# A change to a kernel

A Trainium2 kernel in Tile for eight cores. Each change is traced through the code before it is run; then its result is given, and at the end why.

## The inputs

From the reference program:

~~~python
D_MODEL = 2048
BATCH = 1
SEQ = 256
DEPTH = 1
GRID_W = 64
CTX_LEN = 256
N_MOD = 9
D_FF = 5504
A_HEADS = 8
A_HEAD_DIM = 128
A_DIM = A_HEADS * A_HEAD_DIM
A_CHUNK = 128
ROWS_PER_CHUNK = A_CHUNK // GRID_W
SSD_HEADS = 16
SSD_HEAD_DIM = 64
SSD_DIM = SSD_HEADS * SSD_HEAD_DIM
SSD_GROUPS = 2
SSD_HPG = SSD_HEADS // SSD_GROUPS
SSD_STATE = 128
SSD_CHUNK = 128
CONV_W = 5
XBC_DIM = SSD_DIM + 2 * SSD_GROUPS * SSD_STATE
MIX_DIM = A_DIM + SSD_DIM
IN_COLS = 2 * A_DIM + SSD_DIM + XBC_DIM + 2 * SSD_HEADS
EPS = 1e-6
kernel_name = 'hybrid_gmlp_ssd_macaron_prefix_block'
_first_inputs = setup_float32
_narrow_inputs = setup_float32
~~~

The reference program's inputs, by name, type and shape, before any split over the cores:

~~~text
x: bfloat16 [1, 256, 2048]
c: bfloat16 [1, 2048]
ctx: bfloat16 [1, 256, 2048]
c_ctx: bfloat16 [2048]
w_mod: bfloat16 [1, 2048, 18432]
b_mod: bfloat16 [1, 18432]
norm_ffn1: bfloat16 [1, 2048]
ffn1_w_gate: bfloat16 [1, 2048, 5504]
ffn1_w_up: bfloat16 [1, 2048, 5504]
ffn1_w_down: bfloat16 [1, 5504, 2048]
norm_mix: bfloat16 [1, 2048]
w_in: bfloat16 [1, 2048, 4640]
conv_w: bfloat16 [1, 5, 1536]
conv_b: bfloat16 [1, 1536]
dt_bias: bfloat16 [1, 2, 16]
a_log: bfloat16 [1, 2, 16]
d_skip: bfloat16 [1, 16]
ssd_norm_g: bfloat16 [1, 1024]
gmlp_norm_g: bfloat16 [1, 1024]
gmlp_norm_b: bfloat16 [1, 1024]
gmlp_w_s: bfloat16 [1, 8, 128, 128]
gmlp_b_s: bfloat16 [1, 8, 128]
w_out: bfloat16 [1, 2048, 2048]
norm_ffn2: bfloat16 [1, 2048]
ffn2_w_gate: bfloat16 [1, 2048, 5504]
ffn2_w_up: bfloat16 [1, 2048, 5504]
ffn2_w_down: bfloat16 [1, 5504, 2048]
norm_final: bfloat16 [2048]
~~~

## The kernel

This version passes the check below. Parts that the changes do not touch are left out, as marked.

~~~python
from contextlib import ExitStack
import concourse.bass as bass
import concourse.tile as tile
from concourse import mybir
BF = mybir.dt.bfloat16
U16 = mybir.dt.uint16
F32 = mybir.dt.float32
AF = mybir.ActivationFunctionType
OP = mybir.AluOpType
AX = mybir.AxisListType
ALL = ("core_a", "core_b", "hbm")
EPS = 1e-6
D = 2048
FF = 688
NSEM = 40
def input_shard_spec():
    return {
        "x": (None, None, ALL),
        "ctx": (None, None, ALL),
        "norm_ffn1": (None, ALL),
        "norm_mix": (None, ALL),
        "norm_ffn2": (None, ALL),
        "norm_final": (ALL,),
        "ffn1_w_gate": (None, None, ALL),
        "ffn1_w_up": (None, None, ALL),
        "ffn1_w_down": (None, ALL, None),
        "ffn2_w_gate": (None, None, ALL),
        "ffn2_w_up": (None, None, ALL),
        "ffn2_w_down": (None, None, ALL),
        "dt_bias": (None, None, ALL),
        "a_log": (None, None, ALL),
        "d_skip": (None, ALL),
        "ssd_norm_g": (None, ALL),
        "gmlp_norm_g": (None, ALL),
        "gmlp_norm_b": (None, ALL),
        "gmlp_w_s": (None, ALL, None, None),
        "gmlp_b_s": (None, ALL, None),
        "w_out": (None, None, ALL),
    }
def kernel(tc, ins, outs):
    nc = tc.nc
    with (
        tc.sbuf_pool(name="sb", bufs=1) as sb,
        tc.sbuf_pool(name="dn", bufs=1) as dn,
        tc.psum_pool(name="ps", bufs=1) as ps,
    ):
        with tc.manual_schedule(), ExitStack() as stack:
            _body(tc, nc, ins, outs[0], sb, ps, dn, stack)
def _body(tc, nc, ins, out, sb, ps, dn, stack):
    V, S, G, T, Y = nc.vector, nc.scalar, nc.gpsimd, nc.tensor, nc.sync
    def t(shape, dtype, name, **kw):
        return sb.tile(shape, dtype, name=name, **kw)
    doff = [0]
    def td(shape, dtype, name):
        n = 1
        for z in shape[1:]:
            n *= z
        n = (n * (2 if dtype == BF else 4) + 31) // 32 * 32
        o = doff[0]
        doff[0] += n
        assert doff[0] <= 24576, (name, doff[0])
        return dn.tile(shape, dtype, name=name, offset=o)
    def keep_warm(n, src, tag="tr"):
        pw = ps.tile([128, 256], F32, name="warm", tag=tag, bufs=2 if tag == "tr" else 4)
        for _ in range(n):
            T.matmul(pw[:], idb[:], src, start=True, stop=True)
    def pmm(shape=(128, 512), dtype=F32, name="mm"):
        return ps.tile(list(shape), dtype, name=name, tag="mm", bufs=4)
    def psm(shape, dtype=F32, name="sm"):
        return ps.tile(list(shape), dtype, name=name, tag="sm", bufs=2)
    def ptr(shape, dtype=BF, name="tr"):
        return ps.tile(list(shape), dtype, name=name, tag="tr", bufs=2)
    SS0 = [t([128, 8, 2], F32, f"SS0{w}") for w in range(2)]
    H = [t([128, 8, 516], BF, f"H{j}") for j in range(2)]
    RS = [[t([128, 8, 256 + 4 * h], BF, f"RS{h}{j}") for j in range(2)] for h in range(2)]
    XG = [[H[j][:, :, 258:514] for j in range(2)], [H[j][:, :, 0:256] for j in range(2)]]
    SSQ = [t([128, 8, 2], F32, f"SSQ{h}") for h in range(2)]
    SH3 = t([128, 8, 4], BF, "SH3")
    SH6 = t([128, 8, 4], BF, "SH6")
    CG = t([128, 8, 64], BF, "CG")
    VST = t([128, 8, 4], F32, "VST")
    SSG = t([128, 8, 2], F32, "SSG")
    SSQ2 = t([128, 8, 2], F32, "SSQ2")
    shared = [*SS0, *H, *RS[0], *RS[1], *SSQ, SH3, SH6, CG, VST, SSG, SSQ2]
    A2 = [H[0][:, :, 0:256], H[0][:, :, 258:514], H[1][:, :, 0:256], H[1][:, :, 258:514], RS[0][0][:], RS[0][1][:]]
    AO, SO = RS[0]
    BG = RS[0][1][:, :, 0:128]
    X2G = [RS[1][0][:, :, 0:256], RS[1][1][:, :, 0:256]]
    FIN = RS[1]
    cc = stack.enter_context(tc.collective(replica_groups=[list(range(8))], shared_outs=[z[:] for z in shared], sems=NSEM))
    chain = []
    def dep(a, b):
        tc.add_manual_dep(a.ins, b.ins.name, mybir.DependencyInfo(mybir.DependencyClass.Sync, mybir.DependencyReason.DATA), reason="order")
    def ld(out_, in_, after=None, lag=3):
        i = Y.dma_start(out=out_, in_=in_)
        if len(chain) >= lag:
            dep(i, chain[-lag])
        if after is not None:
            dep(i, after)
        chain.append(i)
        return i
    def ld3(dst, src, n, after=None):
        step = 16 // n
        for k in range(0, 16, step):
            ld(dst[:, k : k + step], src[:, k : k + step], after)
    stA = t([128, 8, 256], BF, "stA", tag="snd", bufs=2)
    stB = t([128, 8, 256], BF, "stB", tag="snd", bufs=2)
    xtok = stA[:, 0:4, :]
    crow = t([32, 128], BF, "crow")
    prow = t([64, 128], BF, "prow")
    V.memset(prow[:], 0.0)
    wrm = t([128, 16], F32, "wrm")
    V.memset(wrm[:], 0.0)
    S.dma_start(out=xtok[:, 0:2, :], in_=ins["x"][0].rearrange("(b p) d -> p b d", p=128))
    pid = Y.partition_id()
    G.dma_start(out=crow[0:16, :], in_=ins["c"][0].rearrange("(k p) -> k p", p=128))
    G.dma_start(out=crow[16:32, :], in_=ins["c_ctx"].rearrange("(k p) -> k p", p=128))
    S.activation(wrm[:], wrm[:], AF.Silu)
    gate1 = t([128, 16, FF], BF, "gate1", tag="gate")
    up1 = t([128, 16, FF], BF, "up1", tag="up")
    gv1 = ins["ffn1_w_gate"][0].rearrange("(kb p) n -> p kb n", p=128)
    alg = t([128, 4], BF, "alg")
    pidg = G.partition_id()
    pidv = V.partition_id()
    pidt = T.partition_id()
    quart = pidt % 4
    bm = ins["b_mod"][0].rearrange("(k n) -> k n", k=9)
    wmv = ins["w_mod"][0].rearrange("(kb p) n -> p kb n", p=128)
    def load_wmod(k, after=None, halves=None):
        if halves is not None:
            for q in range(2):
                ld(halves[q], wmv[:, 8 * q : 8 * q + 8, bass.ds(pid * 256 + k * 2048, 256)], after)
            return halves
        wm = sb.tile([128, 16, 256], BF, name=f"wm{k}", tag="wm", bufs=2)
        ld3(wm, wmv[:, :, bass.ds(pid * 256 + k * 2048, 256)], 2, after)
        return wm
    wm = {}
# ... lines 138 to 143 left out
    def load_w(wt, src, part=None, after=None):
        for a, b in ((0, 344), (344, FF)) if part is None else (((0, 344), (344, FF))[part],):
            ld3(wt[:, :, a:b], src[:, :, a:b], 4, after)
    idf = t([128, 128], F32, "idf")
    onf = t([128, 128], F32, "onf")
    LE = t([128, 128], F32, "LE")
    GE = t([128, 128], F32, "GE")
    LT = t([128, 128], F32, "LT")
    GT = t([128, 128], F32, "GT")
# ... lines 153 to 156 left out
    G.affine_select(out=idf[:], in_=idf[:], compare_op=OP.not_equal, fill=1.0, base=0, pattern=[[-1, 128]], channel_multiplier=1)
# ... lines 158 to 163 left out
    def late_params():
        for i, nme in ((1, "norm_mix"), (2, "norm_ffn2")):
            G.dma_start(out=prw2[2 * i : 2 * i + 2, :], in_=ins[nme][0].rearrange("(j p) -> j p", p=128))
        G.dma_start(out=prw2[6:7, :], in_=ins["ssd_norm_g"][:, :])
        G.dma_start(out=prw2[7:8, :], in_=ins["gmlp_norm_g"][:, :])
        G.dma_start(out=prw2[8:9, :], in_=ins["gmlp_norm_b"][:, :])
        grp = pidg // 4
        coff = [pidg * 128, grp * 128 + 1024, grp * 128 + 1280]
        for i in range(3):
            G.dma_start(out=prw2[10 + 6 * i : 15 + 6 * i, :], in_=ins["conv_w"][0][:, bass.ds(coff[i], 128)])
            G.dma_start(out=prw2[15 + 6 * i : 16 + 6 * i, :], in_=ins["conv_b"][:, bass.ds(coff[i], 128)])
        for h in range(2):
            G.dma_start(out=dsk[64 * h : 64 * h + 64, :], in_=ins["d_skip"][:, h : h + 1].partition_broadcast(64))
        G.dma_start(out=dtb[:], in_=ins["dt_bias"][0].rearrange("a b -> (a b)").partition_broadcast(128))
        G.dma_start(out=gfin[:], in_=ins["norm_final"][:].partition_broadcast(128))
        G.dma_start(out=wsr[:], in_=ins["gmlp_w_s"][0, 0])
        G.dma_start(out=bsr[:], in_=ins["gmlp_b_s"][0, 0].partition_broadcast(128))
# ... lines 181 to 189 left out
    if True:
        nsem = [0]
        def bcast(dst, src, pattern="R p f -> S p R f", a2a=False):
            sem = cc.sems[nsem[0]]
            nsem[0] += 1
            kw = {"rearrange": pattern} if a2a else {"repeat": pattern}
            inc = cc.remote_dma_broadcast_einops(dst, src, remote_sem=sem, **kw)
            cc.wait_inc(sem, inc, acquire=[dst])
        def rstd_cols(dst, src_sum, n, scale):
            G.tensor_scalar(dst, src_sum, scale, EPS, op0=OP.mult, op1=OP.add)
            G.tensor_tensor(out=dst, in0=dst, in1=mhalf[:, 0:n], op=OP.pow)
        ssq0 = t([128, 4], F32, "ssq0")
        junk = t([128, 256], F32, "junk")
        def stream_stats(w):
            for i in range(2 * w, 2 * w + 2):
                q_ = S.activation(junk[:], xtok[:, i, :], AF.Square, accum_out=ssq0[:, i : i + 1])
            bcast(SS0[w][:], ssq0[:, 2 * w : 2 * w + 2])
            return q_
        def stream_cols(w):
            p_ = ptr([128, 2, 256])
            for j in range(2):
                for i in range(2):
                    T.transpose(p_[:, j, i * 128 : i * 128 + 128], xtok[:, 2 * w + i, j * 128 : j * 128 + 128], idb[:])
            V.tensor_copy(xT[:, :, 256 * w : 256 * w + 256], p_[:])
        ssq_done = stream_stats(0)
        for j in range(2):
            G.dma_start(out=prow[9 * j : 9 * j + 9, :], in_=bm[:, bass.ds(pidg * 256 + j * 128, 128)])
        wm[0] = load_wmod(0, ssq_done)
        ld3(gate1[:, :, 0:256], gv1[:, :, 0:256], 2)
        xT = t([128, 2, 512], BF, "xT")
        xnT = stB[:, 0:4, :].rearrange("p (j a) b -> p j (a b)", j=2)
        xn = stA[:, 4:8, :]
# ... lines 222 to 228 left out
        def early_columns():
            p_ = ptr([128, 64])
            T.transpose(p_[:], prow[:], idb[0:64, 0:64])
            V.tensor_copy(pcol[:, 0:20], p_[:, 0:20])
        bmc = pcol[:, 0:18].rearrange("p (j k) -> p k j", j=2)
        modc = t([128, 9, 2, 2], F32, "modc")
        def mod_done(k, pm):
            V.tensor_tensor(out=modc[:, k], in0=pm[:], in1=bmc[:, k, :].unsqueeze(2).to_broadcast([128, 2, 2]), op=OP.add)
        def mod_cols(k, mid=None, new=None, late=False, between=None):
            pm = (new or psm)([128, 2, 2])
            for j in range(2):
                if j and between is not None:
                    between()
                for kb in range(16):
                    w_ = wm[k][kb // 8][:, kb % 8, :] if isinstance(wm[k], list) else wm[k][:, kb, :]
                    T.matmul(pm[:, j, :], w_[:, j * 128 : j * 128 + 128], cT[:, kb, :], start=kb == 0, stop=kb == 15)
            if mid is not None:
# ... lines 246 to 250 left out
        def scale_cols(i, k):
            V.tensor_scalar(Ac[:, i], modc[:, k], 1.0, None, op0=OP.add)
            g = pcol[:, 18 + 2 * i : 20 + 2 * i]
            V.tensor_tensor(out=Ac[:, i], in0=Ac[:, i], in1=g.unsqueeze(2).to_broadcast([128, 2, 2]), op=OP.mult)
        rc0 = t([128, 4], F32, "rc0")
        def normalise(w):
            rs0 = t([128, 2], F32, "rs0", bufs=2)
            V.tensor_reduce(out=rs0[:], in_=SS0[w][:].rearrange("p r f -> p f r"), axis=AX.X, op=OP.add)
            rstd_cols(rc0[:, 2 * w : 2 * w + 2], rs0[:], 2, 1.0 / D)
            for i in range(2 * w, 2 * w + 2):
                V.tensor_scalar(xn[:, i, :], xtok[:, i, :], rc0[:, i : i + 1], None, op0=OP.mult)
            p_ = ptr([128, 2, 256])
            for j in range(2):
                for i in range(2):
                    T.transpose(p_[:, j, i * 128 : i * 128 + 128], xn[:, 2 * w + i, j * 128 : j * 128 + 128], idb[:])
            return p_
        px = normalise(0)
        mod_cols(1, early_columns)
        scale_cols(0, 1)
        pm0 = [pmm([128, 2]) for _ in range(2)]
        for q in range(2):
            for j in range(2):
                for kb in range(8 * q, 8 * q + 8):
                    T.matmul(pm0[j][:], wm[0][:, kb, j * 128 : j * 128 + 128], cT[:, kb, :], start=kb == 0, stop=kb == 15)
        for j in range(2):
            V.tensor_tensor(out=modc[:, 0, j], in0=pm0[j][:], in1=bmc[:, 0, j : j + 1].to_broadcast([128, 2]), op=OP.add)
        hs = [[stB[:, 4 + 2 * w + j, :] for j in range(2)] for w in range(2)]
        def modulate(w, src):
            for j in range(2):
                i = V.tensor_scalar(hs[w][j], src[j], Ac[:, 0, j, w : w + 1], modc[:, 0, j, w : w + 1], op0=OP.mult, op1=OP.add)
                bcast(XG[1 - w][j], hs[w][j])
            return i
        hw = modulate(0, [px[:, j, :] for j in range(2)])
        keep_warm(13, xT[:, 0, 0:256])
        S.activation(negA[:], alg[:], AF.Exp)
        V.tensor_scalar(negA[:], negA[:], -1.0, None, op0=OP.mult)
        S.activation(wrm[:, 1:2], wrm[:, 0:1], AF.Silu)
        ld(xtok[:, 2:4, :], ins["ctx"][0].rearrange("(b p) d -> p b d", p=128), hw)
        stream_stats(1)
        ld3(up1[:, :, 0:256], uv1[:, :, 0:256], 2, hw)
        ld3(gate1[:, :, 256:FF], gv1[:, :, 256:FF], 2)
        ld3(up1[:, :, 256:FF], uv1[:, :, 256:FF], 2)
        def tail_pack(gt, ut, nm):
            tl = t([128, 16, 112], BF, nm, tag="tailw")
            G.memset(tl[:, :, 48:64], 0.0)
            G.tensor_copy(tl[:, :, 0:48], gt[:, :, 640:688])
            G.tensor_copy(tl[:, :, 64:112], ut[:, :, 640:688])
            return tl
        act1 = t([128, 5, 512], BF, "act1")
        act1t = t([128, 512], BF, "act1t")
        G.memset(act1t[32:64, :], 0.0)
        G.memset(act1t[64:128, :], 0.0)
        def act1_of(f):
            return act1[:, f, :] if f < 5 else act1t[:]
        def kblocks():
            return [(j, R) for j in range(2) for R in range(8)]
        HS = [slice(256, 512), slice(0, 256)]
        HW = [1, 0]
        def glu1(h, f, gs, us, n):
            sg = t([128, 256], F32, "sg", tag="k2", bufs=2)
            S.activation(sg[0:n, :], gs, AF.Silu)
            V.tensor_tensor(out=act1_of(f)[0:n, HS[h]], in0=us, in1=sg[0:n, :], op=OP.mult)
        def gu1_pair(h):
            pq4 = [pmm([128, 256]) for _ in range(4)]
            for i, wt in enumerate((gate1, up1)):
                ko = [[(j, R) for R in range(8)] for j in range(2)] if i == 0 else [[(j, R) for R in range(4 * q, 4 * q + 4) for j in range(2)] for q in range(2)]
                for q in range(2):
                    for f in range(2):
                        for n, (j, R) in enumerate(ko[q]):
                            T.matmul(pq4[2 * f + i][:], wt[:, 2 * R + j, f * 128 : f * 128 + 128], XG[h][j][:, R, :], start=q == 0 and n == 0, stop=q == 1 and n == 7)
            for f in range(2):
                glu1(h, f, pq4[2 * f][:], pq4[2 * f + 1][:], 128)
        def gu1_f(h, f, mid=None):
            pg, pu = pmm([128, 256]), pmm([128, 256])
            for wt, pp in ((gate1, pg), (up1, pu)):
                if wt is up1 and mid is not None:
                    mid()
                for n, (j, R) in enumerate(kblocks()):
                    T.matmul(pp[:], wt[:, 2 * R + j, f * 128 : f * 128 + 128], XG[h][j][:, R, :], start=n == 0, stop=n == 15)
            glu1(h, f, pg[:], pu[:], 128)
        def gu1_trio(h, mid):
            pl = [[pmm([128, 256]) for _ in range(3)], None]
            for i, wt in enumerate((gate1, up1)):
                if i:
                    pl[1] = [psm([128, 256]), psm([128, 256]), pmm([128, 256])]
                for q in range(2):
                    for f in range(2, 5):
                        for n, (j, R) in enumerate((j, R) for R in range(4 * q, 4 * q + 4) for j in range(2)):
                            T.matmul(pl[i][f - 2][:], wt[:, 2 * R + j, f * 128 : f * 128 + 128], XG[h][j][:, R, :], start=q == 0 and n == 0, stop=q == 1 and n == 7)
                        if i and q:
                            glu1(h, f, pl[0][f - 2][:], pl[1][f - 2][:], 128)
                if i == 0:
                    mid()
        def gu1_tail(h):
            pt = pmm([128, 256])
            for n, (j, R) in enumerate(kblocks()):
                T.matmul(pt[0:112, :], tail1[:, 2 * R + j, :], XG[h][j][:, R, :], start=n == 0, stop=n == 15)
            glu1(h, 5, pt[0:48, :], pt[64:112, :], 48)
        doff[0] = 0
        d1 = td([128, 6, D], BF, "d1")
        G.memset(d1[32:64, 5, :], 0.0)
        G.memset(d1[64:128, 5, :], 0.0)
        doff[0] = 0
        gu1_pair(1)
        stream_cols(1)
        def context_input():
            pcx = normalise(1)
            V.tensor_copy(xnT[:, :, 256:512], pcx[:])
            return modulate(1, [xnT[:, j, 256:512] for j in range(2)])
        mids = []
        gu1_trio(1, lambda: mids.append(context_input()))
        tail1 = tail_pack(gate1, up1, "tail1")
        late_params()
        gu1_tail(1)
        dv1 = ins["ffn1_w_down"][0]
        for f in range(5):
            ld(d1[:, f, :], dv1[f * 128 : f * 128 + 128, :], mids[0])
        ld(d1[0:48, 5, :], dv1[640:688, :])
        wm[2] = load_wmod(2)
        wm[4] = load_wmod(4)
        wiv = ins["w_in"][0].rearrange("(kb p) n -> p kb n", p=128)
        grpy = pid // 4
        wv = t([128, 16, 132], BF, "wv")
        wdt = t([128, 16, 32], BF, "wdt")
        wi = t([128, 5, 16, 128], BF, "wi")
        IXS, IB, IC, IZ, IU = range(5)
        o1, o2, o3 = 2048, 3072, 4608
        ld(wdt[:], wiv[:, :, o3 : o3 + 32])
        ld3(wv[:, :, 0:128], wiv[:, :, bass.ds(pid * 128 + 1024, 128)], 2)
        ld3(wi[:, IB], wiv[:, :, bass.ds(grpy * 128 + (o2 + 1024), 128)], 2)
        gate2 = t([128, 16, FF], BF, "gate2", tag="gate")
        up2 = t([128, 16, FF], BF, "up2", tag="up")
        def later_columns():
            p_ = ptr([128, 64])
            T.transpose(p_[:], prw2[:], idb[0:64, 0:64])
            V.tensor_copy(pcol[:, 20:46], p_[:, 2:28])
            for i in range(3):
                for tap in range(5):
                    G.tensor_scalar(cdg[:, i, tap, :], idf[:], pcol[:, 28 + 6 * i + tap : 29 + 6 * i + tap], None, op0=OP.mult)
            V.tensor_copy(dskf[:], dsk[:])
            V.tensor_scalar(ddg[:], idb[:], dskf[:], None, op0=OP.mult)
            p_ = ptr([128, 128])
            T.transpose(p_[:], wsr[:], idb[:])
            V.tensor_copy(wsT[:], p_[:])
        def spatial_bias():
            pw = psm([128, 128])
            T.matmul(pw[:], onb[:], wsT[:], start=True, stop=True)
            V.scalar_tensor_tensor(T2[:], pw[:], pcol[:, 26:27], bsr[:], op0=OP.mult, op1=OP.add)
        cdg = t([128, 3, 5, 128], BF, "cdg")
        dskf = t([128, 1], F32, "dskf")
        ddg = t([128, 128], BF, "ddg")
        wsT = t([128, 128], BF, "wsT")
        T2 = t([128, 128], F32, "T2")
        G2 = t([128, 2, 2], F32, "G2")
        x1 = [[t([128, 256], F32, f"x1_{h}{j}") for j in range(2)] for h in range(2)]
        sq = [[None, None], [None, None]]
        def down1(h, j):
            snd = t([128, 8, 256], BF, "snd", bufs=2)
            for s2 in range(4):
                if j == 0 and s2 == 0:
                    pds = [pmm([128, 256]) for _ in range(2)]
                    last = 4 if h == 0 else 5
                    early = [f for f in range(6) if f != last]
                    for f, q in [(f, q) for q in range(2) for f in early] + [(last, 0), (last, 1)]:
                        T.matmul(pds[q][:], d1[:, f, 256 * q : 256 * q + 128], act1_of(f)[:, HS[h]], start=f == 0, stop=f == last)
                    V.tensor_copy(snd[:, 0, :], pds[0][:])
                    S.copy(snd[:, 1, :], pds[1][:])
                    continue
                pd = pmm([128, 2, 256])
                for q in range(2):
                    blk = 2 * (2 * s2 + q) + j
                    for f in range(6):
                        T.matmul(pd[:, q, :], d1[:, f, blk * 128 : blk * 128 + 128], act1_of(f)[:, HS[h]], start=f == 0, stop=f == 5)
                if s2 % 2 == 0:
                    V.tensor_copy(snd[:, 2 * s2 : 2 * s2 + 2, :], pd[:])
                else:
                    i_ = S.copy(snd[:, 2 * s2 : 2 * s2 + 2, :], pd[:])
            bcast(RS[h][j][:, :, 0:256], snd[:], "R p S f -> S p R f", a2a=True)
            return i_
        def resid1(h, j):
            w = HW[h]
            pr = t([128, 256], F32, "rsum", tag="k1", bufs=4)
            V.tensor_reduce(out=pr[:], in_=RS[h][j][:, :, 0:256].rearrange("p r f -> p f r"), axis=AX.X, op=OP.add)
            V.scalar_tensor_tensor(x1[h][j][:], pr[:], G2[:, j, w : w + 1], xT[:, j, HS[h]], op0=OP.mult, op1=OP.add)
            xg = t([128, 256], BF, "xg", bufs=2)
            V.tensor_scalar(xg[:], x1[h][j][:], Ac[:, 1, j, w : w + 1], None, op0=OP.mult)
            bcast(XG[h][j], xg[:])
            sq[h][j] = t([128, 256], BF, f"sq_{h}{j}", tag=f"sq{j}")
            S.activation(sq[h][j][:], x1[h][j][:], AF.Square)
        def resid1b(h):
            pq = psm([128, 2])
            for tb in range(2):
                for j in range(2):
                    T.matmul(pq[:, tb : tb + 1], sq[h][j][:, tb * 128 : tb * 128 + 128], onb[:, 0:1], start=j == 0, stop=j == 1)
            sqs = t([128, 2], F32, "sqs", bufs=2)
            i = V.tensor_copy(sqs[:], pq[:])
            bcast(SSQ[h][:], sqs[:])
            return i
        gu1_pair(0)
        down1(1, 0)
        down1(1, 1)
        mod_cols(2)
        wm[3] = load_wmod(3)
        mod_cols(4)
        ld3(wi[:, IC], wiv[:, :, bass.ds(grpy * 128 + (o2 + 1280), 128)], 2)
        ld3(wi[:, IXS], wiv[:, :, bass.ds(pid * 128 + o2, 128)], 2)
        wm[5] = load_wmod(5)
        ld3(wi[:, IU], wiv[:, :, bass.ds(pid * 128, 128)], 2)
        ld3(wi[:, IZ], wiv[:, :, bass.ds(pid * 128 + o1, 128)], 2)
        later_columns()
        scale_cols(1, 4)
        V.tensor_scalar(G2[:], modc[:, 2], 0.5, None, op0=OP.mult)
        resid1(1, 0)
        resid1(1, 1)
        gu1_f(0, 2)
        spatial_bias()
        for d_ in range(2):
            V.tensor_copy(wv[:, :, 128 + 2 * d_ : 130 + 2 * d_], wdt[:, :, bass.ds(pidv * 2 + 16 * d_, 2)])
        wm[7] = load_wmod(7, halves=[RS[1][q][:, :, 0:256] for q in range(2)])
        def shift3():
            mod_cols(3)
            s3 = t([128, 4], BF, "s3")
            V.tensor_copy(s3[:], modc[:, 3].rearrange("p j w -> p (j w)"))
            bcast(SH3[:], s3[:])
        gu1_f(0, 3, shift3)
        def row_diag(rc, n, nm):
            dg = t([128, n, 128], F32, "dg" + nm, tag="k2" if n > 2 else "k1", bufs=2 if n > 2 else 4)
            for i in range(n):
                V.tensor_scalar(dg[:, i, :], idf[:], rc[:, i : i + 1], None, op0=OP.mult)
            return dg
        def row_bcast(dg, n, outs_):
            pb_ = psm([128, n, 128])
            for i in range(n):
                T.matmul(pb_[:, i, :], onf[:], dg[:, i, :], start=True, stop=True)
            for o, sc in outs_:
                if sc is V:
                    V.tensor_copy(o, pb_[:].rearrange("p a b -> p (a b)"))
                elif sc is None:
                    S.copy(o, pb_[:].rearrange("p a b -> p (a b)"))
                else:
                    S.activation(o, pb_[:].rearrange("p a b -> p (a b)"), AF.Copy, scale=sc)
        def sum_cores(src, n, nm):
            o = t([128, n], F32, nm)
            V.tensor_reduce(out=o[:], in_=src.rearrange("p r f -> p f r"), axis=AX.X, op=OP.add)
            return o
        rcol = [None, None]
        rball = t([128, 512], F32, "rball")
        def mixstats(h):
            sm_ = sum_cores(SSQ[h][:], 2, f"ssum{h}")
            rcol[h] = t([128, 2], F32, f"rcol{h}")
            rstd_cols(rcol[h][:], sm_[:], 2, 1.0 / D)
        def mixrow(h, dg):
            row_bcast(dg, 2, [(rball[:, 256 * HW[h] : 256 * HW[h] + 256], None if h else V)])
        resid1b(1)
        gu1_tail(0)
# ... lines 506 to 512 left out
        def shift_cols(i):
            pb = psm([128, 2])
            for n, (j, R) in enumerate(kblocks()):
                T.matmul(pb[:], wi[:, i, 2 * R + j, :], SH3[:, R, 2 * j : 2 * j + 2], start=n == 0, stop=n == 15)
            V.tensor_copy(bwi[:, i, :], pb[:])
        for j in range(2):
            V.tensor_copy(H[j][:, :, 256:258], SH3[:, :, 2 * j : 2 * j + 2])
        shift_cols(IB)
        shift_cols(IC)
        bv = t([128, 132], F32, "bv")
        bdc = t([128, 4], F32, "bdc")
        pb = psm([128, 4])
        for n, (j, R) in enumerate(kblocks()):
            T.matmul(pb[:], SH3[:, R, 2 * j + 1 : 2 * j + 2].to_broadcast([128, 128]), wv[:, 2 * R + j, 128:132], start=n == 0, stop=n == 15)
        V.tensor_tensor(out=bdc[:], in0=pb[:], in1=dtb[:], op=OP.add)
        pb = psm([128, 132])
        for n, (j, R) in enumerate(kblocks()):
            T.matmul(pb[:], SH3[:, R, 2 * j : 2 * j + 1].to_broadcast([128, 128]), wv[:, 2 * R + j, :], start=n == 0, stop=n == 15)
        V.tensor_copy(bv[:], pb[:])
        V.tensor_tensor(out=bv[:, 128:132], in0=bv[:, 128:132], in1=dtb[:], op=OP.add)
        shift_cols(IXS)
        sent = down1(0, 1)
        load_w(gate2, gv2, 1, sent)
        resid1(0, 0)
        def proj(i):
            pp = ps.tile([128, 257], F32, name="pz", tag="tr", bufs=2) if i == IZ else pmm([128, 257])
            for n, (j, R) in enumerate(kblocks()):
                T.matmul(pp[:], wi[:, i, 2 * R + j, :], H[j][:, R, 0:257], start=n == 0, stop=n == 15)
            V.tensor_copy(bwi[:, i, 0:1], pp[:, 256:257])
            return pp
        def proj_half(pp, i, w):
            for n, (j, R) in enumerate(kblocks()):
                T.matmul(pp[:, 256 * w : 256 * w + 256], wi[:, i, 2 * R + j, :], XG[1 - w][j][:, R, :], start=n == 0, stop=n == 15)
        def group_slice(i, n, off):
            pp = ps.tile([128, n], F32, name="grp", tag="tr", bufs=2)
            for m, (j, R) in enumerate(kblocks()):
                T.matmul(pp[:], wi[:, i, 2 * R + j, :], H[j][:, R, bass.ds(off, n)], start=m == 0, stop=m == 15)
            return pp
        def group_send(pp, i, n, dst, copy):
            o = t([128, n], BF, f"grp{i}")
            i_ = copy(o[:], pp[:])
            bcast(dst, o[:])
            return i_
        def grouped(src):
            return src[:, bass.ds((pidv // 4) * 4, 4), :]
        def pad(src, i):
            tmp = t([128, 256], F32, "ctmp", bufs=2)
            V.tensor_tensor(out=tmp[:].rearrange("p (q n) -> p q n", q=4), in0=grouped(src), in1=rball[:, 0:256].rearrange("p (q n) -> p q n", q=4), op=OP.mult)
            pt_ = t([128, 2, 260], BF, "cpad", bufs=2)
            G.memset(pt_[:, 0, 0:2], 0.0)
            G.memset(pt_[:, 0, 258:260], 0.0)
            V.tensor_scalar(pt_[:, 0, 2:258], tmp[:], bwi[:, i, 0:1], None, op0=OP.add)
            return pt_
        def pad2(pp, i):
            tmp = t([128, 512], F32, "ctmp2", tag="k2", bufs=2)
            if i == IB:
                V.tensor_tensor(out=tmp[:].rearrange("p (q n) -> p q n", q=4), in0=grouped(pp), in1=rball[:].rearrange("p (q n) -> p q n", q=4), op=OP.mult)
            else:
                V.tensor_tensor(out=tmp[:], in0=pp[:], in1=rball[:], op=OP.mult)
            pt_ = t([128, 2, 260], BF, "cpad", bufs=2)
            G.memset(pt_[:, :, 0:2], 0.0)
            G.memset(pt_[:, :, 258:260], 0.0)
            if i == IXS:
                S.activation(pt_[:, 0, 2:258], tmp[:, 0:256], AF.Identity, bias=bwi[:, i, 0:1])
            else:
                V.tensor_scalar(pt_[:, 0, 2:258], tmp[:, 0:256], bwi[:, i, 0:1], None, op0=OP.add)
            V.tensor_scalar(pt_[:, 1, 2:258], tmp[:, 256:512], bwi[:, i, 1:2], None, op0=OP.add)
            return pt_
        def conv(pt_, i):
            pc = pmm([128, 256])
            for tap in range(5):
                T.matmul(pc[:], cdg[:, i, tap, :], pt_[:, 0, tap : tap + 256], start=tap == 0, stop=tap == 4)
            return pc
        def conv2(pt_, i):
            pc = pmm([128, 512])
            for tap in range(5):
                T.matmul(pc[:].rearrange("p (w n) -> p w n", w=2), cdg[:, i, tap, :], pt_[:, :, tap : tap + 256], start=tap == 0, stop=tap == 4)
            return pc
        def silu2(pc, i):
            o = td([128, 512], BF, f"cv{i}")
            for w in range(2):
                ws = slice(256 * w, 256 * w + 256)
                S.activation(o[:, ws], pc[:, ws], AF.Silu, bias=pcol[:, 33 + 6 * i : 34 + 6 * i])
            return o
        def tokmajor(src):
            p__ = ptr([128, 4, 128])
            for tb in range(4):
                T.transpose(p__[:, tb, :], src[:, tb * 128 : tb * 128 + 128], idb[:])
            return p__
        def softplus_b(dts, a):
            V.tensor_tensor(out=a[:], in0=dts[:], in1=negA[:].unsqueeze(1).to_broadcast([128, 2, 4]), op=OP.mult)
        def softplus_a(raw, h, both=True):
            dts = t([128, 2, 4], F32, f"dts{h}")
            S.activation(dts[:], raw[:], AF.Softplus)
            a = t([128, 2, 4], F32, f"aa{h}")
            if both:
                softplus_b(dts, a)
            return dts, a
        rawx = t([128, 2, 4], F32, "rawx")
        gvt = td([128, 2, 128], F32, "gvt")
        vst = t([128, 4], F32, "vst")
        pv = []
        for tb in range(2):
            pp = pmm([128, 132])
            for n, (j, R) in enumerate(kblocks()):
                T.matmul(pp[:], XG[1][j][:, R, tb * 128 : tb * 128 + 128], wv[:, 2 * R + j, :], start=n == 0, stop=n == 15)
            pv.append(t([128, 132], F32, "pv", bufs=2))
            V.scalar_tensor_tensor(pv[tb][:], pp[:], rcol[1][:, tb : tb + 1], bv[:], op0=OP.mult, op1=OP.add)
            V.tensor_copy(rawx[:, tb, :], pv[tb][:, 128:132])
        dtx, ax = softplus_a(rawx, 1, False)
        group_send(group_slice(IC, 64, quart * 64), IC, 64, CG[:], S.copy)
        for tb in range(2):
            S.activation(gvt[:, tb, :], pv[tb][:, 0:128], AF.Gelu, accum_out=vst[:, 2 * tb : 2 * tb + 1])
            S.activation(junk[:, 0:128], gvt[:, tb, :], AF.Square, accum_out=vst[:, 2 * tb + 1 : 2 * tb + 2])
        bcast(VST[:], vst[:])
        resid1(0, 1)
        softplus_b(dtx, ax)
        pu = proj(IU)
        ut = t([128, 256], F32, "ut", tag="k1", bufs=4)
        V.tensor_tensor(out=ut[:], in0=pu[:, 0:256], in1=rball[:, 0:256], op=OP.mult)
        gu = td([128, 256], F32, "gu")
        S.activation(gu[:], ut[:], AF.Gelu, bias=bwi[:, IU, 0:1])
        pz = proj(IZ)
        sqc = resid1b(0)
        zt = t([128, 256], F32, "zt", tag="k1", bufs=4)
        V.tensor_tensor(out=zt[:], in0=pz[:, 0:256], in1=rball[:, 0:256], op=OP.mult)
        E = [td([128, 4, 128], BF, f"E{c}") for c in range(2)]
        EA = [td([128, 4, 128], BF, f"EA{c}") for c in range(2)]
        pe = psm([128, 5, 4])
        T.matmul(pe[:, 0:2, 0:2], LE[:], ax[:, :, 0:2], start=True, stop=True)
        T.matmul(pe[:, 0:2, 2:4], GE[:], ax[:, :, 2:4], start=True, stop=True)
        T.matmul(pe[:, 2:4, :], onf[:], ax[:], start=True, stop=True)
        T.matmul(pe[:, 4, 0:2], GT[:], ax[:, 0, 0:2], start=True, stop=True)
        T.matmul(pe[:, 4, 2:4], LT[:], ax[:, 1, 2:4], start=True, stop=True)
        pacs = []
        for c in range(2):
            pac = pmm([128, 4, 128])
            pacs.append(pac)
            for i in range(4):
                T.matmul(pac[:, i, :], ax[:, c, i : i + 1].to_broadcast([128, 128]), (LE if i < 2 else GE)[:], start=True, stop=True)
        pBs = group_slice(IB, 128, quart * 128 + (quart // 2) * 2)
        ptC = pad(CG[:], IC)
# ... lines 655 to 659 left out
        for c in range(2):
# ... lines 661 to 663 left out
            if c == 0:
                bsent = group_send(pBs, IB, 128, BG, V.tensor_copy)
            S.activation(EA[c][:], pacs[c][:], AF.Exp)
            S.activation(E[c][:], sg_[:], AF.Exp)
        wo = t([128, 16, 256], BF, "wo", tag="wm", bufs=2)
        ld3(wo, ins["w_out"][0].rearrange("(kb p) n -> p kb n", p=128), 2, sqc)
        h6 = [t([128, 8, 256], BF, "h6", tag="snd", bufs=2) for _ in range(2)]
        wm[6] = load_wmod(6, halves=[z[:] for z in h6])
        load_w(up2, uv2)
        def mask_decays(c, eng):
            for i in range(4):
                eng.scalar_tensor_tensor(E[c][:, i, :], E[c][:, i, :], dtx[:, c, i : i + 1], (LE if i < 2 else GE)[:], op0=OP.mult, op1=OP.mult)
        raw = t([128, 2, 4], F32, "rawc")
        praw = []
# ... lines 678 to 684 left out
        pcC = conv(ptC, IC)
        pX = pmm([128, 512])
        proj_half(pX, IXS, 0)
        for tb in range(2):
            V.scalar_tensor_tensor(raw[:, tb, :], praw[tb][:], rcol[0][:, tb : tb + 1], bdc[:], op0=OP.mult, op1=OP.add)
        dgm0 = row_diag(rcol[0], 2, "m0")
        dtc, ac = softplus_a(raw, 0)
        S.activation(wrm[:, 2:3], wrm[:, 0:1], AF.Exp)
        mixrow(0, dgm0)
        proj_half(pX, IXS, 1)
# ... lines 695 to 697 left out
        for tb in range(2):
            T.matmul(pe[:, tb, 0:2], GT[:], ac[:, tb, 0:2], start=True, stop=tb == 1)
            if tb == 0:
                T.matmul(pe[:, tb, 0:2], onf[:], ac[:, 1, 0:2], start=False, stop=True)
            T.matmul(pe[:, tb, 2:4], LT[:], ac[:, tb, 2:4], start=True, stop=tb == 0)
            if tb == 1:
                T.matmul(pe[:, tb, 2:4], onf[:], ac[:, 0, 2:4], start=False, stop=True)
        for d_ in range(2):
            V.tensor_tensor(out=wx[:, 2 * d_ : 2 * d_ + 2], in0=wx[:, 2 * d_ : 2 * d_ + 2], in1=dtx[:, d_, 2 * d_ : 2 * d_ + 2], op=OP.mult)
# ... lines 707 to 712 left out
        V.tensor_tensor(out=m2[:], in0=mu[:], in1=mu[:], op=OP.mult)
# ... lines 714 to 718 left out
        S.activation(we[:], pe[:], AF.Exp)
        S.activation(wrm[:, 1:2], wrm[:, 0:1], AF.Silu)
        pcX = conv2(ptX, IXS)
        cvX = silu2(pcX, IXS)
        ptB = pad2(BG, IB)
        cx = td([128, 256], BF, "cx")
        S.activation(cx[:], pcC[:], AF.Silu, bias=pcol[:, 33 + 6 * IC : 34 + 6 * IC])
        zs = td([128, 256], F32, "zs")
        vn = t([128, 2, 128], BF, "vn")
        for tb in range(2):
            V.tensor_scalar(vn[:, tb, :], gvt[:, tb, :], mu[:, tb : tb + 1], rv[:, tb : tb + 1], op0=OP.subtract, op1=OP.mult)
        EC = [td([128, 4, 128], BF, f"EC{c}") for c in range(2)]
        def ec_products(c):
            G.tensor_tensor(out=EC[c][:], in0=EA[c][:], in1=cx[:, c * 128 : c * 128 + 128].unsqueeze(1).to_broadcast([128, 4, 128]), op=OP.mult)
        ec_products(0)
        pm_ = pmm([128, 256])
        for tb in range(2):
            T.matmul(pm_[:, tb * 128 : tb * 128 + 128], vn[:, tb, :], wsT[:], start=True, stop=True)
        pcB = conv2(ptB, IB)
        cvB = silu2(pcB, IB)
        S.activation(zs[:], zt[:], AF.Silu, bias=bwi[:, IZ, 0:1])
        V.tensor_tensor(out=we[:], in0=we[:], in1=dtc[:], op=OP.mult)
# ... lines 741 to 746 left out
        for tb in range(2):
            V.scalar_tensor_tensor(sT[:, tb * 128 : tb * 128 + 128], pm_[:, tb * 128 : tb * 128 + 128], pcol[:, 25:26], T2[:], op0=OP.mult, op1=OP.add)
        ao = t([128, 256], BF, "ao")
        V.tensor_tensor(out=ao[:], in0=sT[:], in1=gu[:], op=OP.mult)
        bcast(AO[:], ao[:])
        btk = td([128, 4, 128], BF, "btk")
        M = E
        pPs = []
        def b_products():
            pbt = tokmajor(cvB)
            S.copy(btk[:], pbt[:])
            for c in range(2):
                tk = slice(c * 128, c * 128 + 128)
                pPs.append(psm([128, 128]))
                T.matmul(pPs[c][:], cvB[:, tk], cx[:, tk], start=True, stop=True)
        pxt = tokmajor(cvX)
        xtk = td([128, 2, 128], BF, "xtk")
        V.tensor_copy(xtk[:], pxt[:, 0:2, :])
        xw = [td([128, 2, 4, 64], BF, f"xw{c}") for c in range(2)]
        xwx = td([128, 4, 64], BF, "xwx")
        for c in range(2):
            for tb in range(2):
# ... lines 769 to 782 left out
        b_products()
        pm7 = mod_cols(7, new=pmm, late=True)
        for c in range(2):
            V.tensor_tensor(out=E[c][:], in0=E[c][:], in1=pPs[c][:].unsqueeze(1).to_broadcast([128, 4, 128]), op=OP.mult)
        zsg = td([128, 256], F32, "zsg")
        V.tensor_scalar(zsg[:], zs[:], pcol[:, 24:25], None, op0=OP.mult)
        bgu = t([128, 6, 2], F32, "bgu")
        mod_done(7, pm7)
        scale_cols(2, 7)
        x1A = [td([128, 256], F32, f"x1A{j}") for j in range(2)]
        keep_warm(4, xT[:, 0, 0:256], "mm")
        SP = [td([128, 4, 64], BF, f"SP{c}") for c in range(2)]
        for c in range(2):
            far = slice(2 - 2 * c, 4 - 2 * c)
            pS = pmm([128, 4, 64])
            for tb in range(2):
                T.matmul(pS[:].rearrange("p a b -> p (a b)"), btk[:, 2 + tb, :], xw[c][:, tb].rearrange("p a b -> p (a b)"), start=tb == 0, stop=tb == 1)
                if tb == 0:
                    T.matmul(pS[:, far, :].rearrange("p a b -> p (a b)"), btk[:, 1 - c, :], xwx[:, far, :].rearrange("p a b -> p (a b)"), start=False, stop=False)
            S.copy(SP[c][:], pS[:])
        yT = [pmm([128, 128], name=f"yT{c}") for c in range(2)]
        def y_skip(c):
            for hh in range(2):
                T.matmul(yT[c][64 * hh : 64 * hh + 64, :], ddg[:, 64 * hh : 64 * hh + 64], cvX[:, c * 128 : c * 128 + 128], start=True, stop=False)
        def y_local(c, last):
            for hh in range(2):
                for d_ in range(2):
                    T.matmul(yT[c][64 * hh : 64 * hh + 64, :], xtk[:, c, 64 * hh : 64 * hh + 64], M[c][:, 2 * d_ + hh, :], start=False, stop=last and d_ == 1)
        def y_state(c, last):
            for hh in range(2):
                for d_ in range(2):
                    T.matmul(yT[c][64 * hh : 64 * hh + 64, :], SP[c][:, 2 * d_ + hh, :], EC[c][:, 2 * d_ + hh, :], start=False, stop=last and d_ == 1)
        y_skip(0)
        y_skip(1)
        keep_warm(2, xT[:, 0, 0:256], "mm")
        y_state(0, False)
        y_local(0, True)
        y_state(1, False)
        y_local(1, True)
        yo = t([128, 256], BF, "yo")
        V.tensor_copy(wrm[:, 8:16], AO[:, :, 0])
# ... lines 824 to 834 left out
        def attn_out(j):
            for R in range(8):
                T.matmul(pa[j][:], wo[:, R, j * 128 : j * 128 + 128], AO[:, R, :], start=R == 0, stop=False)
        attn_out(0)
        def state_sums():
            pq = psm([128, 2])
            for tb in range(2):
                T.matmul(pq[:, tb : tb + 1], ysq[:, tb * 128 : tb * 128 + 128], onb[:, 0:1], start=True, stop=True)
            sqs = t([128, 2], F32, "sqs", bufs=2)
            V.tensor_copy(sqs[:], pq[:])
            bcast(SSG[:], sqs[:])
# ... lines 846 to 877 left out
        V.tensor_tensor(out=m5A[:], in0=modc[:, 5, :, 0], in1=Ac[:, 2, :, 0], op=OP.mult)
# ... lines 879 to 892 left out
        for j in range(2):
            p__ = ps.tile([128, 2, 128], F32, name="trf", tag="tr", bufs=2)
# ... lines 895 to 910 left out
        for R in range(8):
# ... lines 912 to 915 left out
        def glu2(f, gq, uq, n_):
            V.tensor_copy(bgu[0:n_, f, 0:1], gq[:, 256:257])
            V.tensor_copy(bgu[0:n_, f, 1:2], uq[:, 256:257])
            gs, us = gq[:, 0:256], uq[:, 0:256]
            tg = t([128, 256], F32, "tg", tag="k1", bufs=4)
            tu = t([128, 256], F32, "tu", tag="k1", bufs=4)
            V.tensor_tensor(out=tg[0:n_, :], in0=gs, in1=rb2[0:n_, :], op=OP.mult)
            S.activation(tg[0:n_, :], tg[0:n_, :], AF.Silu, bias=bgu[0:n_, f, 0:1])
            V.tensor_tensor(out=tu[0:n_, :], in0=us, in1=rb2[0:n_, :], op=OP.mult)
            a_ = act2[0:n_, f, :] if f < 5 else act2t[0:n_, :]
            V.scalar_tensor_tensor(a_, tu[0:n_, :], bgu[0:n_, f, 1:2], tg[0:n_, :], op0=OP.add, op1=OP.mult)
            bcast(A2[f] if f < 5 else A2[f][0:48, :, 0:256], a_)
# ... lines 928 to 945 left out
        for n, (j, R) in enumerate(kblocks()):
# ... lines 947 to 964 left out
        def fin_stats(tb):
            ss = t([128, 1], F32, "ssf", bufs=2)
            V.tensor_reduce(out=ss[:], in_=FIN[tb][:, :, 256 : 258 + 2 * tb].bitcast(F32), axis=AX.XY, op=OP.add)
            S.activation(ss[:], ss[:], AF.Sqrt, scale=1.0 / D, bias=epsc[:])
            V.reciprocal(rfin[:, tb : tb + 1], ss[:])
        def fin_out(tb, a, b, eng):
            if eng is V:
                V.tensor_scalar(ots[tb][:, a:b, :], FIN[tb][:, a:b, 0:256], rfin[:, tb : tb + 1], None, op0=OP.mult)
            else:
                S.activation(ots[tb][:, a:b, :], FIN[tb][:, a:b, 0:256], AF.Copy, scale=rfin[:, tb : tb + 1])
            q_ = S if eng is S and tb else Y
            q_.dma_start(out=out[0, tb * 128 : tb * 128 + 128, a * 256 : b * 256], in_=ots[tb][:, a:b, :].rearrange("p r f -> p (r f)"))
# ... lines 977 to 997 left out
~~~

## The check

Each version is built for the chip and then run in the instruction-level simulator with its race detector on. The run must end, and the outputs must be finite and agree with the reference within bounds. A version can fail by a data race, a semaphore race, a deadlock, NaN or inf, wrong values, a read of memory that it has not written, or a refusal by the build. The simulator fills memory that was never written with NaN and refuses most reads of bytes that still belong to an earlier tile. Tile gives a tile its slot at its first write; tiles of one tag take their slots in the order in which the code first writes them, while other ready work may be reordered; a deadlock over slots is found when the kernel is built.

## Change 1, to the kernel above

~~~diff
--- before.py
+++ after.py
@@ -23,7 +23,6 @@
         "norm_final": (ALL,),
         "ffn1_w_gate": (None, None, ALL),
         "ffn1_w_up": (None, None, ALL),
-        "ffn1_w_down": (None, ALL, None),
         "ffn2_w_gate": (None, None, ALL),
         "ffn2_w_up": (None, None, ALL),
         "ffn2_w_down": (None, None, ALL),
@@ -72,7 +71,8 @@
         return ps.tile(list(shape), dtype, name=name, tag="tr", bufs=2)
     SS0 = [t([128, 8, 2], F32, f"SS0{w}") for w in range(2)]
     H = [t([128, 8, 516], BF, f"H{j}") for j in range(2)]
-    RS = [[t([128, 8, 256 + 4 * h], BF, f"RS{h}{j}") for j in range(2)] for h in range(2)]
+    RS = [[t([128, 9 - h, 256 + 4 * h], BF, f"RS{h}{j}") for j in range(2)] for h in range(2)]
+    TG = [RS[0][1], RS[0][0]]
     XG = [[H[j][:, :, 258:514] for j in range(2)], [H[j][:, :, 0:256] for j in range(2)]]
     SSQ = [t([128, 8, 2], F32, f"SSQ{h}") for h in range(2)]
     SH3 = t([128, 8, 4], BF, "SH3")
@@ -82,9 +82,9 @@
     SSG = t([128, 8, 2], F32, "SSG")
     SSQ2 = t([128, 8, 2], F32, "SSQ2")
     shared = [*SS0, *H, *RS[0], *RS[1], *SSQ, SH3, SH6, CG, VST, SSG, SSQ2]
-    A2 = [H[0][:, :, 0:256], H[0][:, :, 258:514], H[1][:, :, 0:256], H[1][:, :, 258:514], RS[0][0][:], RS[0][1][:]]
-    AO, SO = RS[0]
-    BG = RS[0][1][:, :, 0:128]
+    A2 = [H[0][:, :, 0:256], H[0][:, :, 258:514], H[1][:, :, 0:256], H[1][:, :, 258:514], RS[0][0][:, 0:8, :], RS[0][1][:, 0:8, :]]
+    AO, SO = [z[:, 0:8, :] for z in RS[0]]
+    BG = RS[0][1][:, 0:8, 0:128]
     X2G = [RS[1][0][:, :, 0:256], RS[1][1][:, :, 0:256]]
     FIN = RS[1]
     cc = stack.enter_context(tc.collective(replica_groups=[list(range(8))], shared_outs=[z[:] for z in shared], sems=NSEM))
@@ -111,6 +111,9 @@
     V.memset(prow[:], 0.0)
     wrm = t([128, 16], F32, "wrm")
     V.memset(wrm[:], 0.0)
+    for z in RS[0]:
+        for a in (32, 96):
+            V.memset(z[a : a + 32, :, :], 0.0)
     S.dma_start(out=xtok[:, 0:2, :], in_=ins["x"][0].rearrange("(b p) d -> p b d", p=128))
     pid = Y.partition_id()
     G.dma_start(out=crow[0:16, :], in_=ins["c"][0].rearrange("(k p) -> k p", p=128))
@@ -298,8 +301,6 @@
             return tl
         act1 = t([128, 5, 512], BF, "act1")
         act1t = t([128, 512], BF, "act1t")
-        G.memset(act1t[32:64, :], 0.0)
-        G.memset(act1t[64:128, :], 0.0)
         def act1_of(f):
             return act1[:, f, :] if f < 5 else act1t[:]
         def kblocks():
@@ -346,10 +347,13 @@
             for n, (j, R) in enumerate(kblocks()):
                 T.matmul(pt[0:112, :], tail1[:, 2 * R + j, :], XG[h][j][:, R, :], start=n == 0, stop=n == 15)
             glu1(h, 5, pt[0:48, :], pt[64:112, :], 48)
+            bcast(TG[h][0:48, 1:9, :], act1t[0:48, HS[h]])
+            bcast(TG[h][64:112, 0:8, :], act1t[0:48, HS[h]])
         doff[0] = 0
-        d1 = td([128, 6, D], BF, "d1")
-        G.memset(d1[32:64, 5, :], 0.0)
-        G.memset(d1[64:128, 5, :], 0.0)
+        d1 = td([128, 5, D], BF, "d1")
+        d1t = td([128, 4, 256], BF, "d1t")
+        for a in (32, 96):
+            G.memset(d1t[a : a + 32, :, :], 0.0)
         doff[0] = 0
         gu1_pair(1)
         stream_cols(1)
@@ -364,8 +368,9 @@
         gu1_tail(1)
         dv1 = ins["ffn1_w_down"][0]
         for f in range(5):
-            ld(d1[:, f, :], dv1[f * 128 : f * 128 + 128, :], mids[0])
-        ld(d1[0:48, 5, :], dv1[640:688, :])
+            ld(d1[:, f, :], dv1[bass.ds(pid * FF + f * 128, 128), :], mids[0])
+        for e in range(2):
+            ld(d1t[64 * e : 64 * e + 48, :, :], dv1.rearrange("(q e n) c -> e n q c", q=4, e=2)[e, 640:688, :, bass.ds(pid * 256, 256)])
         wm[2] = load_wmod(2)
         wm[4] = load_wmod(4)
         wiv = ins["w_in"][0].rearrange("(kb p) n -> p kb n", p=128)
@@ -409,29 +414,37 @@
             for s2 in range(4):
                 if j == 0 and s2 == 0:
                     pds = [pmm([128, 256]) for _ in range(2)]
-                    last = 4 if h == 0 else 5
-                    early = [f for f in range(6) if f != last]
-                    for f, q in [(f, q) for q in range(2) for f in early] + [(last, 0), (last, 1)]:
+                    last = 4
+                    for f, q in [(f, q) for q in range(2) for f in range(last)] + [(last, 0), (last, 1)]:
                         T.matmul(pds[q][:], d1[:, f, 256 * q : 256 * q + 128], act1_of(f)[:, HS[h]], start=f == 0, stop=f == last)
                     V.tensor_copy(snd[:, 0, :], pds[0][:])
                     S.copy(snd[:, 1, :], pds[1][:])
                     continue
+                if h == 0 and j == 0 and s2 == 3:
+                    for jj in range(2):
+                        tail_rows(0, jj)
                 pd = pmm([128, 2, 256])
                 for q in range(2):
                     blk = 2 * (2 * s2 + q) + j
-                    for f in range(6):
-                        T.matmul(pd[:, q, :], d1[:, f, blk * 128 : blk * 128 + 128], act1_of(f)[:, HS[h]], start=f == 0, stop=f == 5)
+                    for f in range(5):
+                        T.matmul(pd[:, q, :], d1[:, f, blk * 128 : blk * 128 + 128], act1_of(f)[:, HS[h]], start=f == 0, stop=f == 4)
                 if s2 % 2 == 0:
                     V.tensor_copy(snd[:, 2 * s2 : 2 * s2 + 2, :], pd[:])
                 else:
                     i_ = S.copy(snd[:, 2 * s2 : 2 * s2 + 2, :], pd[:])
-            bcast(RS[h][j][:, :, 0:256], snd[:], "R p S f -> S p R f", a2a=True)
+            bcast(RS[h][j][:, 0:8, 0:256], snd[:], "R p S f -> S p R f", a2a=True)
             return i_
+        def tail_rows(h, j):
+            w = HW[h]
+            pt = pmm([128, 256])
+            for q in range(4):
+                T.matmul(pt[:], d1t[:, q, j * 128 : j * 128 + 128], TG[h][:, 2 * q + 1, :], start=q == 0, stop=q == 3)
+            V.scalar_tensor_tensor(x1[h][j][:], pt[:], G2[:, j, w : w + 1], xT[:, j, HS[h]], op0=OP.mult, op1=OP.add)
         def resid1(h, j):
             w = HW[h]
             pr = t([128, 256], F32, "rsum", tag="k1", bufs=4)
-            V.tensor_reduce(out=pr[:], in_=RS[h][j][:, :, 0:256].rearrange("p r f -> p f r"), axis=AX.X, op=OP.add)
-            V.scalar_tensor_tensor(x1[h][j][:], pr[:], G2[:, j, w : w + 1], xT[:, j, HS[h]], op0=OP.mult, op1=OP.add)
+            V.tensor_reduce(out=pr[:], in_=RS[h][j][:, 0:8, 0:256].rearrange("p r f -> p f r"), axis=AX.X, op=OP.add)
+            V.scalar_tensor_tensor(x1[h][j][:], pr[:], G2[:, j, w : w + 1], x1[h][j][:], op0=OP.mult, op1=OP.add)
             xg = t([128, 256], BF, "xg", bufs=2)
             V.tensor_scalar(xg[:], x1[h][j][:], Ac[:, 1, j, w : w + 1], None, op0=OP.mult)
             bcast(XG[h][j], xg[:])
@@ -460,6 +473,8 @@
         later_columns()
         scale_cols(1, 4)
         V.tensor_scalar(G2[:], modc[:, 2], 0.5, None, op0=OP.mult)
+        for j in range(2):
+            tail_rows(1, j)
         resid1(1, 0)
         resid1(1, 1)
         gu1_f(0, 2)
@@ -531,6 +546,7 @@
         V.tensor_copy(bv[:], pb[:])
         V.tensor_tensor(out=bv[:, 128:132], in0=bv[:, 128:132], in1=dtb[:], op=OP.add)
         shift_cols(IXS)
+        V.tensor_copy(wrm[:, 8:16], RS[0][0][:, 0:8, 0])
         sent = down1(0, 1)
         load_w(gate2, gv2, 1, sent)
         resid1(0, 0)
~~~

### Trace

1. The hunks in order.
- Spec: `ffn1_w_down` is no longer sharded.
- `RS[0][0]` and `RS[0][1]` grow from 8 to 9 rows of 256; `TG = [RS[0][1], RS[0][0]]`.
- `A2[4]`, `A2[5]`, `AO`, `SO` and `BG` are cut to rows 0:8.
- Vector zeroes partitions 32:64 and 96:128 of both RS[0] tiles.
- The `act1t` memsets go.
- `gu1_tail` gains two broadcasts, hence four new semaphores.
- `d1` shrinks to five blocks; `d1t` [128,4,256] appears, with memsets and two loads.
- `down1` contracts five blocks and calls `tail_rows(0, jj)` at h=0, j=0, s2=3.
- `tail_rows` uses tag "mm" and writes `x1`; `resid1` adds onto it.
- `tail_rows(1, j)` is called after `G2`.
- A Vector copy from `RS[0][0]` into `wrm[:, 8:16]` precedes `down1(0, 1)`.

2. Weights. `ffn1_w_down` becomes the full 5504 by 2048 array. `dv1[bass.ds(pid * FF + f * 128, 128), :]` reads rows 688·pid+128f: core 0, f=0 gives 0..127; core 3, f=2 gives 2320..2447; core 7, f=4 gives 5328..5455. The rows 640..687 of each shard remain. `pid` belongs to Y and `ld` issues on Y. The tail view has n = 5504/8 = 688; `[e, 640:688, :, bass.ds(pid * 256, 256)]` is [48,4,256], equal to `d1t[64e:64e+48]`. Slot (e,q) holds the tail of core 2q+e, restricted to this core's output columns.

3. Does the layout of TG match those slots? The broadcast into `TG[h][0:48, 1:9, :]` puts core R at row R+1; the one into `[64:112, 0:8, :]` puts it at row R. The matmul reads row 2q+1: low partitions give core 2q, high partitions core 2q+1. For q=0 row 1 gives cores 0 and 1; q=2 row 5 gives 4 and 5; q=3 row 7 gives 6 and 7. Every core counts once.

4. Are the remaining contraction partitions defined? Rows 1, 3, 5 and 7 are received on 0:48 and 64:112. Partitions 48:64 and 112:128 lie in the memset blocks, in both TG and `d1t`. Row 0 low and row 8 high are never read by the matmul. The starts 32 and 96 with 32 partitions stay within one quadrant. `act1t` is now read only at 0:48, which `glu1(h, 5, ..., 48)` writes, so losing its memsets exposes nothing.

5. Could a remote broadcast land on partitions 32:48 before the local memset? The memset precedes `modulate(0, ...)` on Vector, whose queue is strict FIFO according to the Trainium skill. A remote core's `gu1_tail(1)` contracts `XG[1]` from all eight cores, so its send follows this core's `hs` send. The tail for h=0 is later still. Closed, with the memset behind a data dependency.

6. Can `down1(0, 0)` overwrite `RS[0][0]` while another core still reads it as `TG[1]`? The sender's s2=3 block starts with `tail_rows(0, jj)`, needing `TG[0]` from every core. A core produces that tail from `gu1_tail(0)` matmuls issued after its own `tail_rows(1, j)` matmuls, and the Trainium skill states that matmuls start and complete in program order. The s2=3 `S.copy` into `snd` comes after those waiting matmuls, and the broadcast needs that copy. Every reader of `TG[1]` is therefore done.

7. The same question for `down1(0, 1)` onto `RS[0][1]`, held by `TG[0]`. `V.tensor_copy(wrm[:, 8:16], RS[0][0][:, 0:8, 0])` waits for the `RS[0][0]` blocks of all cores. Each such block was sent after that core's two `tail_rows(0, ...)` matmul groups. The following `snd` copies at s2=0 and s2=2 are on Vector behind this copy, and the broadcast needs them. The copy therefore does real work. Its destination is [128,8], its source [128,8]; `wrm` columns 0..2, which Scalar uses, are disjoint.

8. Is there a wait cycle across cores? `tail_rows(0)` needs peers' `gu1_tail(0)`, which precedes their `down1(0, 0)`; the `wrm` copy needs peers' `down1(0, 0)`, whose call is in left-out lines. Neither wait requires a peer to have passed it.

9. PSUM. In `down1(0, 0)` the "mm" tiles run pds0, pds1, pd1, pd2, tail, tail, pd3 over four slots. The first tail reuses pds0, evacuated by Vector; the second reuses pds1, evacuated by Scalar. Each tail is freed by its own `scalar_tensor_tensor`. In `down1`, `stop=f == 4` and `last = 4` agree, and the first-pair loop starts both groups at f=0 in separate banks.

10. Arithmetic. `tail_rows` writes x1 = tail·G2 + xT, and `resid1` writes x1 = sum·G2 + x1 in the same dtype and addresses. `tail_rows(1, j)` follows the `G2` write and precedes `resid1(1, j)`; `tail_rows(0, jj)` lies in `down1(0, 0)`, which must precede `resid1(0, 0)`. `TG[h][:, row, :]` carries `act1t[0:48, HS[h]]`, the same token half used in `x1[h]`. The input has one PSUM tensor only, which is legal for Vector.

11. Space. d1 is 5·2048·2 = 20480 bytes and d1t 4·256·2 = 2048, together 22528, under 24576. RS[0] adds 2·512 = 1024 bytes; the full SBUF total cannot be formed.

12. Semaphores. Printed broadcasts, by trips: SS0 2, XG 4, down1 4, xg 4, SSQ 2, SH3 1, CG/VST/BG 3, AO 1, SSG 1, glu2 6: 28. Left-out ones plausibly cover SO, SH6, two X2G, SSQ2 and two or three FIN pieces, 35 or 36; with four new ones, 39 or 40, against `NSEM = 40`. The exact count rests on left-out lines and is not decided here.

13. Later aliases. Rows 0:8 keep the shapes seen by `AO`, `SO`, `BG` and `A2`; the `A2[5]` slice `[0:48, :, 0:256]` has 8 rows. Whether left-out lines near `wm = {}` touch `RS[0]` cannot be seen.

14. No fault was found. The riskiest access is the reuse of `RS[0][1]` by `down1(0, 1)`, closed by the `wrm` copy; next is `RS[0][0]`, closed by the placement of `tail_rows` before s2=3. The remaining doubt is the semaphore count and unseen lines. The forecast is a pass.

Verdict before the run: it passes the check (chance of passing: 77 in 100).

### Result

The version passed the check.

## Why change 1 passed

A near version failed with a data race:

~~~text
concourse.bass_interp.WorkerRaceCondition: Worker process crashed during simulation: 1 (exit code 1), 2 (exit code 1), 3 (exit code 1), 4 (exit code 1), 5 (exit code 1), 6 (exit code 1), 7 (exit code 1), 8 (exit code 1)
Worker 1 raised bass_rust.RaceCondition: Multi-core race on RS00_109: prior op issued by core 0, current op issued by core 2 (detected on core 0)
WRITE(RS00_109) without proper synchronization with prior op WRITE(RS00_109) which is core 0 Pool instruction #14, but this WRITE is only synchronized with core 0 Pool instructions through #13.
Prior Instruction I-316 :  PL Memset out=[dt.bfloat16@RS00_109_set+73728:[[2304, 32], [1, 2304]]] mode=Const constant=0  layer=timed_kernel
[cut]
~~~

From that version to this one:

~~~diff
--- before.py
+++ after.py
@@ -112,4 +112,7 @@
     wrm = t([128, 16], F32, "wrm")
     V.memset(wrm[:], 0.0)
+    for z in RS[0]:
+        for a in (32, 96):
+            V.memset(z[a : a + 32, :, :], 0.0)
     S.dma_start(out=xtok[:, 0:2, :], in_=ins["x"][0].rearrange("(b p) d -> p b d", p=128))
     pid = Y.partition_id()
@@ -287,7 +290,4 @@
         S.activation(wrm[:, 1:2], wrm[:, 0:1], AF.Silu)
         ld(xtok[:, 2:4, :], ins["ctx"][0].rearrange("(b p) d -> p b d", p=128), hw)
-        for z in RS[0]:
-            for a in (32, 96):
-                G.memset(z[a : a + 32, :, :], 0.0)
         stream_stats(1)
         ld3(up1[:, :, 0:256], uv1[:, :, 0:256], 2, hw)
~~~

The riskiest access is the zeroing of `RS[0]`, because peers later push into the same partitions: `TG[1]` is `RS[0][0]`, and `bcast(TG[h][0:48, 1:9, :], ...)` covers partitions 32 to 47 of the memset block 32 to 63. A peer's push must come after this core's memset.

The line that keeps it right is `V.memset(z[a : a + 32, :, :], 0.0)`, near the start. `modulate(0, ...)` writes `hs` on Vector later, Vector's queue is strict FIFO (the Trainium skill), and the `hs` broadcast waits for that write. A peer's `gu1_tail(1)` contracts `XG[1]` from all eight cores, so its push follows this memset.

The near version used `G.memset` after `modulate(0, ...)` had already sent `hs`. Pool's memset then lay in none of the dependencies that release the peer's tail. The `cc.wait_inc` in `bcast` does not help: it makes this core's later accesses of the acquired buffer wait, and it holds back no peer's push for an earlier local memset. The message says so: core 2's write is ordered with Pool only through #13, while the memset is #14. Offset 73728 is 32 rows of 2304, partition 32 of RS00. The 0:48 broadcast is likely the writing partner, since the message does not name it.

The rule, from the message, is that a remote write needs a chain back to the local write. Neither version was run on a chip.

The trace in hindsight. The pass was forecast for the real reason: step 5 closed the memset against the peers' sends through `modulate(0, ...)` and `XG[1]`. Steps 6 and 7 closed the two reuses of `RS[0]`, by the place of `tail_rows` and by the `wrm` copy.

One clause is false, without effect: step 7 gives Scalar only columns 0..2 of `wrm`, but the opening `S.activation(wrm[:], wrm[:], AF.Silu)` reads and writes all 16, and Tile orders the later copy after it. Step 14 ranked the two reuses as the riskiest accesses and left out the zeroing, which is where the near version failed. Recounted: 28 printed broadcasts, 22528 bytes, 1024 added bytes, source rows 5328 to 5455.

Step 12 partly guessed at left-out broadcasts, and steps 8 and 13 met left-out lines. The pass settles that 40 semaphores and the SBUF space suffice.

To carry over. When a buffer that peers push into is zeroed locally, check that the memset precedes the very send that releases the peers' first push, by a wait or by standing on its queue ahead of a compute write that this send waits for; a memset issued after that send is not ordered before it.
